# Two-layer token mixer with gated recurrence, differential attention and Fourier branches

A Trainium2 kernel in raw Bass, and a series of changes to it. Each change is traced through the code, then its result is given.

Every engine loops over two layers, and each layer multiplies activations by 128-column weight blocks. The sync queue loads a block into one of two slots of `w_raw`, the gpsimd engine splits it into `w_hi` and `w_lo`, and the tensor engine sums three partial products into PSUM banks 0 to 2, one bank for each tile of 384 tokens. The semaphores `w_split`, `tile_done` and `tile_free` count blocks and order loading, multiplying and evacuation. In the attention heads the query and key blocks are normalised, rotated and split before `scores`. The softmax weights are then transposed and applied to the values through PSUM banks 6 and 7, which the tensor and scalar engines take in turn, each by its own `ring` count.

## The inputs

The reference program's inputs, by name, type and shape:

~~~text
x_prompt: float32 [1, 128, 1024]
x_sample: float32 [1, 1024, 1024]
c: float32 [1, 1024]
cache_diff_k: float32 [1, 2, 128, 4, 2, 64]
cache_diff_v: float32 [1, 2, 128, 4, 128]
state_hgrn: float32 [1, 2, 2, 4, 128, 128]
c_ctx: float32 [1024]
ada_w: float32 [2, 1024, 3072]
ada_b: float32 [2, 3072]
norm_g: float32 [2, 1024]
w_in: float32 [2, 1024, 8704]
hgrn_lb: float32 [2, 2, 512]
hgrn_norm_g: float32 [2, 512]
diff_qn_g: float32 [2, 64]
diff_kn_g: float32 [2, 64]
diff_lambda: float32 [2, 4, 64]
diff_subln_g: float32 [2, 128]
w_branch_a: float32 [2, 512, 1024]
w_branch_b: float32 [2, 512, 1024]
w_branch_c: float32 [2, 512, 1024]
w_out: float32 [2, 1024, 1024]
~~~

## The kernel

This version passes the check below. Parts that the changes do not touch are left out, as marked.

~~~python
from contextlib import ExitStack
import math
import numpy as np
import concourse.bass as bass
from concourse import mybir
F32 = mybir.dt.float32
F32R = mybir.dt.float32r
U8 = mybir.dt.uint8
ALU = mybir.AluOpType
ACT = mybir.ActivationFunctionType
AX = mybir.AxisListType
P = 128
D_MODEL = 1024
DEPTH = 2
T_LAT = 1024
T_CTX = 128
T = T_LAT + T_CTX
GRID_W = 64
EPS = 1e-6
HEADS = 4
DH_B = 64
ROPE_BASE = 10000.0
KD = D_MODEL // P
TILE = 384
NT = T // TILE
CH = T // P
CL = T_LAT // P
CTX = CL
LEVELS = 7
KEYS = T
A0, ZA0, B0, ZB0, MA0, MB0, C0, ZC0, MC0, O0, NBLK = 0, 16, 20, 32, 36, 52, 68, 72, 76, 92, 100
IDENT, ONES, HEAD_ONES, ROT = range(4)
MASKS = 5
PC_LB = 0
PC_NG = PC_LB + DEPTH * 2 * HEADS
PC_HG = PC_NG + DEPTH * KD
PC_QN = PC_HG + DEPTH * HEADS
PC_KN = PC_QN + DEPTH
PC_SG = PC_KN + DEPTH
PC_AB = PC_SG + DEPTH
PC_LAM = PC_AB + DEPTH * 3 * KD
PC_C = PC_LAM + DEPTH * 4 * DH_B
PC_LI = PC_C + KD * 2
PC_ALL = PC_LI + DEPTH
def mixer_kernel(nc, x_in, w_full, w_half, ada_w, params, squares, masks, rope, dft_t, dft_c,
                 cache_k, cache_v, state_in, x_out, k_out, v_out, state_out):
    x_keep = nc.dram_tensor("x_keep", (KD, P, T), F32).ap()
    UNIT = 4 * T
# ... lines 49 to 55 left out
    def at(name, shape, dtype, offset):
        assert offset % 4 == 0
        return nc.alloc_sbuf_tensor_at(name, shape, dtype, offset=offset, align_bytes=4)
# ... lines 59 to 61 left out
    X = at("X", [P, KD, T], F32, off_x)
# ... lines 63 to 86 left out
    SPACE = nc.sbuf_usable_end - off_s
# ... lines 88 to 146 left out
    with ctx:
        ps = ctx.enter_context(nc.psum_tensor("ps", [P, 8, 512], F32))
        def sem(name):
            return ctx.enter_context(nc.semaphore(name))
# ... lines 151 to 189 left out
        UNITS = len(units)
        unit_at = {u: i for i, u in enumerate(units)}
        uses = [sum(1 for i in range(UNITS) if i % 5 == b) for b in range(5)]
        def both_ways(pair, c, half):
            base = pair[:, c * P:c * P + 1]
            return bass.AP(base.tensor, base.offset, [base.ap[0], [2 * half, P // (2 * half)],
                                                      [T + half, 2], [1, half]])
        def alone(eng, semaphore, value, semaphore2=None, value2=None):
            eng.wait_ge(semaphore, value)
            if semaphore2 is not None:
                eng.wait_ge(semaphore2, value2)
            eng.sem_inc(passed, 1)
        @block.sync
        def _(sp):
            def fetch(n, slot, src, cols):
                sp.wait_ge(w_split, n)
                sp.dma_start(w_raw[:, slot, 0:cols], src).then_inc(w_loaded[slot], 16)
            with sp.Fori(0, DEPTH) as l:
                def fulls(first, count, at_n):
                    with sp.Fori(0, count // 2) as i:
                        for s in range(2):
                            fetch(l * NBLK + (i * 2 + (at_n + s)), s, w_full[l, i * 2 + (first + s)], KD * P)
                def merges(first, half, at_n):
                    with sp.Fori(0, KD) as j:
                        fetch(l * NBLK + (j * 2 + at_n), 0, w_full[l, j + first], KD * P)
                        fetch(l * NBLK + (j * 2 + at_n + 1), 1, w_half[l, j + half], 4 * P)
# ... lines 216 to 222 left out
        def _(pool):
            pool.sem_inc(w_split, 1)
            def split(n, slot, kt):
                alone(pool, w_loaded[slot], n * 8 + (16 - 8 * slot), tile_done[NT - 1], n)
                raw = w_raw[:, slot, 0:kt * P].rearrange("p (k c) -> p k c", k=kt)
                pool.tensor_copy(w_hi[:, slot, 0:kt, :], raw).then_inc(w_hi_done, 1)
                pool.wait_ge(w_hi_done, n + 1)
                pool.tensor_tensor(w_lo[:, slot, 0:kt, :], raw, w_hi[:, slot, 0:kt, :].bitcast(F32),
                                   ALU.subtract).then_inc(w_split, 1)
            with pool.Fori(0, DEPTH) as l:
                def fulls(count, at_n):
                    with pool.Fori(0, count // 2) as i:
                        for s in range(2):
                            split(l * NBLK + (i * 2 + (at_n + s)), s, KD)
                def merges(at_n):
                    with pool.Fori(0, KD) as j:
                        split(l * NBLK + (j * 2 + at_n), 0, KD)
                        split(l * NBLK + (j * 2 + at_n + 1), 1, 4)
# ... lines 241 to 247 left out
        def _(pe):
            for t in range(NT):
                pe.sem_inc(tile_done[t], 1)
            def product(slot, t, k, kt, hi, lo):
                cols = slice(t * TILE, (t + 1) * TILE)
                for i, (w, r) in enumerate(((w_hi, hi), (w_lo, hi), (w_hi, lo))):
                    mm = pe.matmul(ps[:, t, 0:TILE], w[:, slot, k, :], r[:, k, cols],
                                   start=(k == 0 and i == 0), stop=(k == kt - 1 and i == 2))
                return mm
            def project(n, slot, kt=KD, hi=h_hi, lo=h_lo, tiles=range(NT)):
                if tiles[0] == 0:
                    pe.wait_ge(w_split, n + 2)
                for t in tiles:
                    pe.wait_ge(tile_free[t], n)
                    for k in range(kt):
                        mm = product(slot, t, k, kt, hi, lo)
                    mm.then_inc(tile_done[t], 1)
            def project_as_split(n, slot, his, los):
                pe.wait_ge(w_split, n + 2)
                for t in range(NT):
                    pe.wait_ge(tile_free[t], n)
                for k in range(KD):
                    pe.wait_ge(his, l * KD + (k + 1))
                    pe.wait_ge(los, l * KD + (k + 1))
                    for t in range(NT):
                        mm = product(slot, t, k, KD, h_hi, h_lo)
                        if k == KD - 1:
                            mm.then_inc(tile_done[t], 1)
# ... lines 276 to 294 left out
            with pe.Fori(0, DEPTH) as l:
# ... lines 296 to 301 left out
                with pe.Fori(0, HEADS) as h:
# ... lines 303 to 307 left out
                    for i, (kind, lev, g) in enumerate(units):
# ... lines 309 to 329 left out
                        for c in range(3 * g, 3 * g + 3):
# ... lines 331 to 347 left out
                            else:
                                last = c == CTX
                                mm = pe.matmul(o, a_v[:, c, :], a_at[:, cs], start=True, stop=last)
                                if not last:
                                    pe.matmul(o, a_sf[:, c, :], a_qf[:, cs], start=False, stop=False)
                                    mm = pe.matmul(o, a_sb[:, c, :], a_qb[:, cs], start=False, stop=True)
                        mm.then_inc(a_mm, 1)
                def tails(n_first, count0, normed):
                    for s in range(HEADS):
                        if normed:
                            for t in range(NT):
                                pe.wait_ge(z_sq_s, l * 24 + (count0 + 3 * s + t + 1))
                                if s:
                                    pe.wait_ge(z_rs_s, l * 24 + (count0 + 3 * s))
                                pe.matmul(ps[:, 3 + t, 0:TILE], ones, z_sq[:, s % 2, t * TILE:(t + 1) * TILE],
                                          start=True, stop=True).then_inc(z_sum, 1)
                        project(l * NBLK + (n_first + s), s % 2)
                tails(ZA0, 0, True)
                with pe.Fori(0, HEADS // 2) as hp:
                    for hh in range(2):
                        a = l * HEADS + (hp * 2 + hh)
                        n0 = l * NBLK + (hp * 6 + (B0 + 3 * hh))
                        project(n0, hh % 2)
                        project(n0 + 1, (hh + 1) % 2)
                        for m, (sq, banks) in enumerate(((b_sq, (3, 4, 5)), (b_sq2, (6, 7, 3)))):
                            for t in range(NT):
                                pe.wait_ge(b_raw_s, a * 6 + (3 * m + t + 1))
                                if m and banks[t] == 3:
                                    pe.wait_ge(b_rs_s, a * 6 + 1)
                                pe.matmul(ps[:, banks[t], 0:TILE], head_ones, sq[:, t * TILE:(t + 1) * TILE],
                                          start=True, stop=True).then_inc(b_sum, 1)
                        project(n0 + 2, hh % 2, tiles=(0,))
                        for m in range(2):
                            pe.wait_ge(b_rs_s, a * 6 + (3 if m == 0 else 5))
                            pe.wait_ge(b_qn, a * 2 + (m + 1))
                            for i in range(2):
                                pe.matmul(ps[:, 4 + 2 * m + i, :], rot_m, b_n[:, m, i * 512:(i + 1) * 512],
                                          start=True, stop=True).then_inc(b_rot, 1)
                        project(n0 + 2, hh % 2, tiles=(1, 2))
                        pe.wait_ge(b_vt_s, a + 1)
                        for g in range(3):
                            for c in range(3 * g, 3 * g + 3):
                                mm = pe.transpose(ps[:, g, (c % 3) * P:(c % 3 + 1) * P],
                                                  b_vt[:, c * P:(c + 1) * P], ident)
                            mm.then_inc(b_vtr, 1)
                        pe.wait_ge(b_lo, a + 1)
                        pe.wait_ge(b_hi, a * 3 + 3)
                        pe.wait_ge(b_cache, 32 * a + 32)
                        pe.wait_ge(b_vtok, a * 3 + 3)
                        ring = 0
                        def ring_bank():
                            nonlocal ring
                            ring += 1
                            return ps[:, 6 + (ring - 1) % 2]
                        def transposed(i, g):
                            if g == 0:
                                pe.wait_ge(b_w, a * CH + (i + 1))
                            if ring > 1:
                                pe.wait_ge(b_ev, a * 30 + (ring - 1))
                            o = ring_bank()
                            for c in range(1 if i == CTX else 3):
                                kt = 3 * g + c
                                mm = pe.transpose(o[:, c * P:(c + 1) * P],
                                                  b_p[i % 3][:, 0, kt * P:(kt + 1) * P], ident)
                            mm.then_inc(b_tr, 1)
                        def values(i):
                            pe.wait_ge(b_ev, a * 30 + ring)
                            o = ring_bank()
                            wide = P if i == CTX else 2 * P
                            for kt in range(1 if i == CTX else CH):
                                vt = CH if i == CTX else kt
                                mm = pe.matmul(o[:, 0:wide], b_v[:, vt, :], b_wt[:, kt, 0:wide],
                                               start=(kt == 0), stop=(kt == CH - 1 or i == CTX))
                            mm.then_inc(b_tr, 1)
                        def scores(i, m):
                            if i:
                                pe.wait_ge(b_exp, a * 18 + (2 * i + m - 1))
                            rows = slice(m * DH_B, (m + 1) * DH_B)
                            qs = slice(i * P, (i + 1) * P)
                            for t in range(1 if i == CTX else NT):
                                ks = slice(T, T + P) if i == CTX else slice(t * TILE, (t + 1) * TILE)
                                o = ps[:, 3 * m + t, 0:ks.stop - ks.start]
                                pe.matmul(o, b_qs[:, m, qs], b_kh[:, m, ks], start=True, stop=False)
                                mm = pe.matmul(o, b_qs[rows, m, qs], b_kl[rows, ks], start=False, stop=True)
                            mm.then_inc(b_sc, 1)
                        for i in range(CH):
                            scores(i, 0)
                            if i % 2 == 0 and i >= 4:
                                values(i - 3)
                            if i >= 2:
                                transposed(i - 2, 0)
                                transposed(i - 2, 1)
                            scores(i, 1)
                            if i >= 2:
                                transposed(i - 2, 2)
                        for g in range(3):
                            transposed(CTX - 1, g)
                        values(CTX - 1)
                        transposed(CTX, 0)
                        values(CTX)
                        assert ring == 30
                tails(ZB0, 12, True)
                def merge(n_first, order):
                    with pe.Fori(0, KD) as j:
                        n = l * NBLK + (j * 2 + n_first)
                        project(n, 0)
                        pe.wait_ge(y_lo_s, l * 12 + 4 * (order + 1))
                        pe.wait_ge(y_hi_s, l * 12 + 4 * (order + 1))
                        project(n + 1, 1, 4, y_hi, y_lo)
                merge(MA0, 0)
                merge(MB0, 1)
                with pe.Fori(0, HEADS // 2) as gp:
                    for s in range(2):
                        project(l * NBLK + (gp * 2 + (C0 + s)), s)
                    for s in range(2):
                        g1 = l * HEADS + (gp * 2 + s)
# ... lines 464 to 468 left out
                        for d2 in range(4):
                            pe.wait_ge(c_out, g1 * 3)
                            for dd in range(2):
                                re, im, tab = parts[2 * d2 + dd]
                                o = ps[:, 3 + d2, dd * 256:(dd + 1) * 256]
                                mm = pe.matmul(o, c_z[:, re, :], c_t[:, 0, :], start=True, stop=im is None)
                                if im is not None:
                                    mm = pe.matmul(o, c_z[:, im, :], c_t[:, tab, :], start=False, stop=True)
                            mm.then_inc(c_mm, 1)
                        mm = pe.matmul(ps[:, 7, 0:256], c_u[:, s, T_LAT:T], c_t[:, 0, :], start=True, stop=True)
# ... lines 479 to 492 left out
        def _(act):
# ... lines 494 to 520 left out
            def rstd(out, bank, scale, done):
                act.activation(out, ps[:, bank, 0:TILE], ACT.Ln, bias=epsc[:, 0:1], scale=scale)
                act.drain()
                act.activation(out, out, ACT.Exp, scale=-0.5).then_inc(done, 1)
            with act.Fori(0, DEPTH) as l:
# ... lines 526 to 538 left out
                with act.Fori(0, HEADS) as h:
# ... lines 540 to 543 left out
                    for t in range(NT):
                        act.wait_ge(tile_done[t], n0 + 2)
                        act.activation(a_sig[:, t, :], ps[:, t, 0:TILE], ACT.Sigmoid).then_inc(a_act, 1)
                    for d, (f, kk) in enumerate(((a_ff, a_kf), (a_fb, a_kb))):
                        for t in range(NT):
                            cs = slice(t * TILE, (t + 1) * TILE)
                            act.wait_ge(tile_done[t], n0 + (d + 3))
                            act.activation(f[:, cs], ps[:, t, 0:TILE], ACT.Sigmoid)
                            act.activation(kk[:, cs], ps[:, t, 0:TILE], ACT.Sigmoid, scale=-1.0)\
# ... lines 553 to 555 left out
                    def mix(lev):
                        act.wait_ge(a_kup, a * 8 + lev + 1)
                        if lev >= 2:
                            act.wait_ge(a_mm, a * UNITS + (unit_at["level", lev - 2, 2] + 1))
                        v = lambda x: x.rearrange("p (b two j) -> p b two j", two=2, j=1 << lev)
                        for side, k in enumerate((a_kf, a_kb)):
                            ins = act.activation(v(a_km[:, lev % 2, :])[:, :, side, :],
                                                 v(k)[:, :, side, :], ACT.Copy)
                        ins.then_inc(a_mix, 1)
                    mix(0)
                    for t in range(NT):
                        act.wait_ge(tile_done[t], n0 + 5)
                        act.activation(a_vt[:, t * TILE:(t + 1) * TILE], ps[:, t, 0:TILE], ACT.Copy)\
                           .then_inc(tile_free[t], 1)
                    act.drain()
                    act.sem_inc(a_vt_s, 1)
                    for i, (kind, lev, g) in enumerate(units):
# ... lines 573 to 575 left out
                        if kind in ("vtok", "ktf", "ktb"):
                            act.wait_ge(a_mm, a * UNITS + (i + 1))
                            dst = {"vtok": a_v, "ktf": a_ktf, "ktb": a_ktb}[kind]
                            act.activation(dst[:, 3 * g:3 * g + 3, :], src3, ACT.Copy)\
                               .then_inc(a_vtok if kind == "vtok" else a_kt_s, 1)
                        if kind == "level" and g == 0 and lev + 1 < LEVELS:
                            mix(lev + 1)
# ... lines 583 to 603 left out
                def tails(n_first, count0, src0, normed):
                    def squares(s):
                        for t in range(NT):
                            cs = slice(t * TILE, (t + 1) * TILE)
                            act.activation(z_sq[:, s % 2, cs], X[:, src0 + s, cs], ACT.Square)\
                               .then_inc(z_sq_s, 1)
                    act.drain()
                    if normed:
                        squares(0)
                    for s in range(HEADS):
                        if normed:
                            act.preload_act_table_set("natural_log_exp_and_others")
                        if s >= 2:
                            act.wait_ge(z_done, l * 12 + (count0 // 3 + s - 1))
                        if normed:
                            for t in range(NT):
                                act.wait_ge(z_sum, l * 24 + (count0 + 3 * s + t + 1))
                                rstd(z_rs[:, s % 2, t * TILE:(t + 1) * TILE], 3 + t, 1.0 / P, z_rs_s)
                            if s + 1 < HEADS:
                                squares(s + 1)
                        for t in range(NT):
                            act.wait_ge(tile_done[t], l * NBLK + (n_first + s + 2))
                            act.activation(z_sz[:, s % 2, t * TILE:(t + 1) * TILE], ps[:, t, 0:TILE],
                                           ACT.Silu).then_inc(tile_free[t], 1)
                        act.drain()
                        act.sem_inc(z_act, 1)
                tails(ZA0, 0, 0, True)
                act.preload_act_table_set("natural_log_exp_and_others")
                act.wait_ge(z_done, l * 12 + 4)
                with act.Fori(0, HEADS // 2) as hp:
                    for hh in range(2):
                        h = hp * 2 + hh
                        a = l * HEADS + (hp * 2 + hh)
                        n0 = l * NBLK + (hp * 6 + (B0 + 3 * hh))
                        act.dma_start(b_rope[:, :, :], rope).then_inc(rope_in, 16)
                        act.dma_start(b_k[:, T_LAT:T], cache_k[l, h]).then_inc(b_cache, 16)
                        act.dma_start(b_v[:, CL, :], cache_v[l, h]).then_inc(b_cache, 16)
                        for m, (raw, sq) in enumerate(((b_raw, b_sq), (b_raw2, b_sq2))):
                            for t in range(NT):
                                cs = slice(t * TILE, (t + 1) * TILE)
                                act.wait_ge(tile_done[t], n0 + (m + 2))
                                act.activation(sq[:, cs], ps[:, t, 0:TILE], ACT.Square).then_inc(b_raw_s, 1)
                                act.activation(raw[:, cs], ps[:, t, 0:TILE], ACT.Copy).then_inc(tile_free[t], 1)
                        for m, (rs, banks) in enumerate(((b_rs, (3, 4, 5)), (b_rs2, (6, 7, 3)))):
                            for t in range(NT):
                                act.wait_ge(b_sum, a * 6 + (3 * m + t + 1))
                                rstd(rs[:, t * TILE:(t + 1) * TILE], banks[t], 1.0 / DH_B, b_rs_s)
                        own = [slice(m * DH_B, (m + 1) * DH_B) for m in range(2)]
                        def value_tile(t):
                            act.wait_ge(tile_done[t], n0 + 4)
                            act.activation(b_vt[:, t * TILE:(t + 1) * TILE], ps[:, t, 0:TILE], ACT.Copy)\
                               .then_inc(tile_free[t], 1)
                        value_tile(0)
                        act.wait_ge(b_qk, a * 2 + 1)
                        for m in range(2):
                            ins = act.activation(b_qs[own[m], m, :], b_q[own[m], :], ACT.Copy)
                        ins.then_inc(b_hi, 1)
                        value_tile(1)
                        act.wait_ge(b_cache, 32 * a + 32)
                        act.wait_ge(b_qk, a * 2 + 2)
                        for m in range(2):
                            ins = act.activation(b_kh[own[m], m, :], b_k[own[m], :], ACT.Copy)
                        ins.then_inc(b_hi, 1)
                        value_tile(2)
                        act.drain()
                        act.sem_inc(b_vt_s, 1)
                        for m in range(2):
                            ins = act.activation(b_kh[own[1 - m], m, :], b_k[own[m], :], ACT.Copy)
                        ins.then_inc(b_hi, 1)
                        act.wait_ge(b_qn, a * 2 + 2)
                        act.dma_start(k_out[l, h], b_n[:, 1, T_LAT:T]).then_inc(b_kv_out, 16)
                        act.dma_start(v_out[l, h], b_vt[:, T_LAT:T]).then_inc(b_kv_out, 16)
                        for g in range(3):
                            act.wait_ge(b_vtr, a * 3 + (g + 1))
                            src = ps[:, g, 0:TILE].rearrange("p (c t) -> p c t", c=3)
                            if g < 2:
                                act.activation(b_v[:, 3 * g:3 * g + 3, :], src, ACT.Copy).then_inc(b_vtok, 1)
                            else:
                                act.activation(b_v[:, 6:8, :], src[:, 0:2, :], ACT.Copy)
                                act.activation(b_v[:, CH, :], src[:, 2, :], ACT.Copy)
                                act.drain()
                                act.sem_inc(b_vtok, 1)
                        act.wait_ge(b_kv_out, 32 * a + 32)
                        ring = 0
                        def weights_read(i, g):
                            nonlocal ring
                            act.wait_ge(b_tr, a * 30 + (ring + 1))
                            half, k = (i % 2) * P, 1 if i == CTX else 3
                            act.activation(b_wt[:, 3 * g:3 * g + k, half:half + P],
                                           ps[:, 6 + ring % 2, 0:k * P].rearrange("p (c t) -> p c t", c=k),
                                           ACT.Copy).then_inc(b_ev, 1)
                            ring += 1
                        def values_read(i):
                            nonlocal ring
                            first, wide = (i * P, P) if i == CTX else ((i - 1) * P, 2 * P)
                            alone(act, b_tr, a * 30 + (ring + 1))
                            act.activation(X[:, hp * 2 + (4 + hh), first:first + wide],
                                           ps[:, 6 + ring % 2, 0:wide], ACT.Copy).then_inc(b_ev, 1)
                            ring += 1
                        def exponentials(i, m):
                            act.wait_ge(b_max, a * 18 + (2 * i + m + 1))
                            if i == CTX:
                                src, dst = ps[:, 3 * m, 0:P], b_p[i % 3][:, m, 0:P]
                            else:
                                src = ps[:, 3 * m:3 * m + 3, 0:TILE]
                                dst = b_p[i % 3][:, m, :].rearrange("p (a b) -> p a b", a=NT)
                            act.activation(dst, src, ACT.Exp, bias=stat[:, i % 3, m:m + 1],
                                           accum_out=stat[:, i % 3, 2 + m:3 + m]).then_inc(b_exp, 1)
                        for i in range(CH):
                            exponentials(i, 0)
                            if i % 2 == 0 and i >= 4:
                                values_read(i - 3)
                            if i >= 2:
                                for g in range(3):
                                    weights_read(i - 2, g)
                            exponentials(i, 1)
                        for g in range(3):
                            weights_read(CTX - 1, g)
                        values_read(CTX - 1)
                        weights_read(CTX, 0)
                        values_read(CTX)
                tails(ZB0, 12, 4, True)
                def split_y(src, order):
                    act.wait_ge(z_done, l * 12 + (8, 8, 12)[order])
                    for k in range(HEADS):
                        act.activation(y_hi[:, k, :], src[:, k, :], ACT.Copy).then_inc(y_hi_s, 1)
                def merge(n_first, order):
                    with act.Fori(0, KD) as j:
                        n = l * NBLK + (j * 2 + n_first)
                        for t in range(NT):
                            act.wait_ge(tile_done[t], n + 2)
                            act.wait_ge(m_done, l * 72 + (j * 3 + 24 * order))
                            act.activation(m_g[:, t, :], ps[:, t, 0:TILE], ACT.Sigmoid).then_inc(tile_free[t], 1)
                        act.drain()
                        act.sem_inc(m_gate, 1)
                split_y(X, 0)
                merge(MA0, 0)
# ... lines 741 to 747 left out
                with act.Fori(0, HEADS // 2) as gp:
# ... lines 749 to 756 left out
                    for s in range(2):
# ... lines 758 to 762 left out
                        act.wait_ge(c_mm, g1 * 5 + 5)
                        act.activation(c_ri[:, CTX, :], ps[:, 7, 0:256], ACT.Copy).then_inc(c_ri_s, 1)
                        for q in range(2):
                            dst = yb[:, gp * 2 + s, 0:T_LAT].rearrange("p (c d) -> p d c", d=8)[:, 4 * q:4 * q + 4, :]
# ... lines 767 to 790 left out
        def _(dve):
# ... lines 792 to 797 left out
            for l in range(DEPTH):
                ins = dve.tensor_tensor(lbt[:, l, :, :], lbp[:, l], lbt[:, 2, :, :], ALU.subtract)
            ins.then_inc(lb_sub, 1)
            lp = par[:, PC_LAM:PC_LAM + DEPTH * 4 * DH_B].rearrange("p (l a c) -> p l a c", l=DEPTH, a=4)
            for l in range(DEPTH):
# ... lines 803 to 838 left out
            SEGMENTS = ((0, T_LAT, 0), (T_LAT, T, 1))
            with dve.Fori(0, DEPTH) as l:
                dve.wait_ge(n_rs_s, l * NT + NT)
                for k in range(KD):
# ... lines 843 to 846 left out
                    for lo_, hi_, which in SEGMENTS:
                        ins = dve.tensor_scalar(n_h[:, k % 2, lo_:hi_], n_t[:, k % 2, lo_:hi_],
                                                amul[:, l, k, which:which + 1], mod[:, l, k, which:which + 1],
                                                ALU.mult, ALU.add)
                    ins.then_inc(n_aff, 1)
                    dve.wait_ge(n_hi, l * KD + (k + 1))
                    dve.tensor_tensor(h_lo[:, k, :], n_h[:, k % 2, :], h_hi[:, k, :].bitcast(F32),
                                      ALU.subtract).then_inc(n_lo, 1)
                with dve.Fori(0, HEADS) as h:
                    a = l * HEADS + h
# ... lines 857 to 860 left out
                    for d, (f, kk) in enumerate(((a_ff, a_kf), (a_fb, a_kb))):
                        dve.wait_ge(a_act, a * 5 + (d + 4))
                        ins = dve.tensor_scalar(kk[:, :], kk[:, :], oml[:, l, d, bass.ds(h, 1)], None, ALU.mult)
                        if d:
                            ins.then_inc(a_kup, 1)
                        dve.tensor_scalar(f[:, :], f[:, :], oml[:, l, d, bass.ds(h, 1)], lbv[:, l, d, bass.ds(h, 1)],
                                          ALU.mult, ALU.add)
# ... lines 868 to 871 left out
                    def sides(x, lev):
                        v = x[:, :].rearrange("p (b two j) -> p b two j", two=2, j=1 << lev)
                        return v[:, :, 0, :], v[:, :, 1, :]
                    def k_up(lev):
                        dve.wait_ge(a_mix, a * LEVELS + (lev + 1))
                        shape = (P, T >> (lev + 1), 1 << lev)
                        (f_l, f_r), (b_l, b_r) = sides(a_ff, lev), sides(a_fb, lev)
                        k_l, k_r = sides(a_kf, lev)[0], sides(a_kb, lev)[1]
                        dve.tensor_tensor(k_l, k_l, f_r[:, :, 0:1].broadcast_to(shape), ALU.mult)
                        dve.tensor_tensor(k_r, k_r, b_l[:, :, 0:1].broadcast_to(shape), ALU.mult)\
                           .then_inc(a_kup, 1)
# ... lines 883 to 894 left out
                    def masked(kind, lev, g, table):
                        i = unit_at[kind, lev, g]
                        alone(dve, a_mm, a * UNITS + (i + 1))
                        dve.copy_predicated(
                            a_at[:, g * TILE:(g + 1) * TILE].rearrange("p (c t) -> p c t", c=3),
                            mask[:, table, :].unsqueeze(1).broadcast_to((P, 3, P)),
                            ps[:, 3 + i % 5, 0:TILE].rearrange("p (c t) -> p c t", c=3))\
                           .then_inc(a_free[i % 5], 1)
# ... lines 903 to 919 left out
                    for g in range(3):
# ... lines 921 to 930 left out
                        dve.drain()
                        dve.sem_inc(a_free[i % 5], 1)
                    for g in range(3):
                        i = unit_at["ub", 0, g]
# ... lines 935 to 942 left out
                    for g in range(3):
                        dve.sem_inc(a_free[banks[g] - 3], 1)
                    dve.sem_inc(a_st, 1)
                    dve.sem_inc(a_fin_s, 1)
                def tails(src, src0, dst, count0, gain):
                    for s in range(HEADS):
                        o, y = src[:, src0 + s, :], dst[:, s, :]
                        if gain is not None:
                            dve.wait_ge(z_rs_s, l * 24 + (count0 * 3 + 3 * s + 3))
                            g = (par[:, bass.ds(l * HEADS + (PC_HG + s), 1)] if gain == "a"
                                 else gsub[:, bass.ds(l, 1)])
                            dve.scalar_tensor_tensor(y, o, g, z_rs[:, s % 2, :], ALU.mult, ALU.mult)
                            dve.drain()
                            o = y
                        dve.wait_ge(z_act, l * 12 + (count0 + s + 1))
                        dve.tensor_tensor(y, o, z_sz[:, s % 2, :], ALU.mult).then_inc(z_done, 1)
                tails(X, 0, X, 0, "a")
                with dve.Fori(0, HEADS // 2) as hp:
                    for hh in range(2):
                        a = l * HEADS + (hp * 2 + hh)
                        for m, (raw, rs, dst) in enumerate(((b_raw, b_rs, b_q), (b_raw2, b_rs2, b_k))):
                            gain = gq[:, bass.ds(l, 1)] if m == 0 else par[:, bass.ds(l + PC_KN, 1)]
                            dve.wait_ge(b_rs_s, a * 6 + (3 * m + 3))
                            dve.scalar_tensor_tensor(b_n[:, m, :], raw[:, :], gain, rs[:, :],
                                                     ALU.mult, ALU.mult).then_inc(b_qn, 1)
                            dve.drain()
                            if m == 0:
                                dve.wait_ge(rope_in, a * 16 + 16)
                            dve.tensor_tensor(dst[:, 0:T_LAT], b_n[:, m, 0:T_LAT], b_rope[:, 0, :], ALU.mult)
                            ctx_at = T_LAT if m == 0 else T
                            dve.tensor_copy(dst[:, ctx_at:ctx_at + P], b_n[:, m, T_LAT:T])
                        for m, dst in enumerate((b_q, b_k)):
                            dve.wait_ge(b_rot, a * 4 + (2 * m + 2))
                            dve.tensor_tensor(b_rc[:, :].rearrange("p (a b) -> p a b", a=2),
                                              ps[:, 4 + 2 * m:6 + 2 * m, :],
                                              b_rope[:, 1, :].rearrange("p (a b) -> p a b", a=2), ALU.mult)
                            dve.drain()
                            dve.tensor_tensor(dst[:, 0:T_LAT], dst[:, 0:T_LAT], b_rc[:, :], ALU.add)\
                               .then_inc(b_qk, 1)
                            dve.drain()
                        halves = [slice(x * DH_B, (x + 1) * DH_B) for x in range(2)]
                        dve.wait_ge(b_hi, a * 3 + 1)
                        for m in range(2):
                            dve.tensor_tensor(b_qs[halves[1 - m], m, :], b_q[halves[m], :],
                                              b_qs[halves[m], m, :].bitcast(F32), ALU.subtract)
                        dve.wait_ge(b_hi, a * 3 + 2)
                        for m in range(2):
                            ins = dve.tensor_tensor(b_kl[halves[m], :], b_k[halves[m], :],
                                                    b_kh[halves[m], m, :].bitcast(F32), ALU.subtract)
                        ins.then_inc(b_lo, 1)
                        def greatest(i, m):
                            dve.wait_ge(b_sc, a * 18 + (2 * i + m + 1))
                            src = ps[:, 3 * m, 0:P] if i == CTX else ps[:, 3 * m:3 * m + 3, 0:TILE]
                            dve.tensor_reduce(stat[:, i % 3, m:m + 1], src, AX.X if i == CTX else AX.XY,
                                              ALU.max, negate=True).then_inc(b_max, 1)
                        def weights(i):
                            e, p, wide = i % 3, b_p[i % 3], P if i == CTX else T
                            dve.wait_ge(b_exp, a * 18 + (2 * i + 2))
                            dve.reciprocal(stat[:, e, 4:6], stat[:, e, 2:4])
                            dve.drain()
                            dve.tensor_tensor(stat[:, e, 6:7], stat[:, e, 5:6], lam_n[:, bass.ds(l, 1)], ALU.mult)
                            dve.tensor_scalar(p[:, 0, 0:wide], p[:, 0, 0:wide], stat[:, e, 4:5], None, ALU.mult)
                            dve.drain()
                            dve.scalar_tensor_tensor(p[:, 0, 0:wide], p[:, 1, 0:wide], stat[:, e, 6:7],
                                                     p[:, 0, 0:wide], ALU.mult, ALU.add).then_inc(b_w, 1)
                        for i in range(CH):
# ... lines 1009 to 1011 left out
                            greatest(i, 1)
                        weights(CTX)
                tails(X, 4, yb, 4, "b")
                def split_y(src, order):
                    for k in range(HEADS):
                        dve.wait_ge(y_hi_s, l * 12 + (4 * order + k + 1))
                        dve.tensor_tensor(y_lo[:, k, :], src[:, k, :], y_hi[:, k, :].bitcast(F32),
                                          ALU.subtract).then_inc(y_lo_s, 1)
                def merge(n_first, order):
                    with dve.Fori(0, KD) as j:
# ... lines 1022 to 1044 left out
                R = math.sqrt(0.5)
# ... lines 1046 to 1072 left out
                for k in range(KD):
                    dve.wait_ge(o_hi, l * KD + (k + 1))
                    dve.tensor_tensor(h_lo[:, k, :], X[:, k, :], h_hi[:, k, :].bitcast(F32),
                                      ALU.subtract).then_inc(o_lo, 1)
                alone(dve, o_xin, l * 16 + 16)
                with dve.Fori(0, KD) as j:
                    n = l * NBLK + (j + O0)
                    for t in range(NT):
                        dve.wait_ge(tile_done[t], n + 2)
                        for lo_, hi_, which in SEGMENTS:
# ... lines 1083 to 1085 left out
                            ins = dve.scalar_tensor_tensor(
                                X[:, j, lo_:hi_], ps[:, t, lo_ - t * TILE:hi_ - t * TILE],
                                mod[:, l, j + 2 * KD, which:which + 1], X[:, j, lo_:hi_], ALU.mult, ALU.add)
                        ins.then_inc(tile_free[t], 1)
                    dve.drain()
                    dve.sem_inc(o_res, 1)
                dve.drain()
def square_constants():
    ident = np.eye(P, dtype=np.float32)
    ones = np.ones((P, P), np.float32)
    head_ones = np.kron(np.eye(2), np.ones((DH_B, DH_B))).astype(np.float32)
    rot = np.zeros((P, P), np.float32)
    nf = DH_B // 4
    for b in range(0, P, 2 * nf):
        for i in range(nf):
            rot[b + nf + i, b + i] = -1.0
            rot[b + i, b + nf + i] = 1.0
    return np.ascontiguousarray(np.stack([ident, ones, head_ones, rot], axis=1))
def level_masks():
    s, t = np.meshgrid(np.arange(P), np.arange(P), indexing="ij")
    out = []
    for lev in range(MASKS):
        half = 1 << lev
        same = (s // (2 * half)) == (t // (2 * half))
        out.append(same & (s // half != t // half))
    out.append(s == t)
    return np.ascontiguousarray(np.stack(out, axis=1).astype(np.float32))
def rope_tables():
    nf = DH_B // 4
    inv = (np.float32(ROPE_BASE) ** (-np.arange(nf, dtype=np.float32) / np.float32(nf))).astype(np.float32)
    tok = np.arange(T_LAT)
    row, colm = (tok // GRID_W).astype(np.float32), (tok % GRID_W).astype(np.float32)
    ang = np.concatenate([row[None, :] * inv[:, None]] * 2 + [colm[None, :] * inv[:, None]] * 2, axis=0)
    ang = np.concatenate([ang, ang], axis=0)
    return np.ascontiguousarray(np.stack([np.cos(ang), np.sin(ang)], axis=1).astype(np.float32))
def dft_tables():
    k = np.arange(P)
    ang = 2 * np.pi * np.outer(k, k) / P
    c, s = np.cos(ang), np.sin(ang)
    t = np.stack([np.concatenate([c, -s], 1), np.concatenate([s, c], 1), np.concatenate([-s, -c], 1)], axis=1)
    cc = np.zeros((P, 2, CH, P))
    for d in range(8):
        th = 2 * np.pi * np.outer(k, 8 * k + d) / T_LAT
        cc[:, 0, d], cc[:, 1, d] = np.cos(th), np.sin(th)
    cc[:, :, 0:8] /= math.sqrt(T_LAT * P)
    cc[:, 0, CTX], cc[:, 1, CTX] = c / P, s / P
    return np.ascontiguousarray(t.astype(np.float32)), np.ascontiguousarray(cc.astype(np.float32))
def blocks_of(w, n_k):
    L, _, n = w.shape
    w = w.reshape(L, n_k, P, n // P, P)
    return w.transpose(0, 3, 2, 1, 4).reshape(L, n // P, P, n_k * P)
def kernel(x_prompt, x_sample, c, cache_diff_k, cache_diff_v, state_hgrn, c_ctx, ada_w, ada_b, norm_g,
# ... lines 1138 to 1141 left out
    L = DEPTH
# ... lines 1143 to 1145 left out
    def heads(*which):
        return np.stack([sec(i) for i in which], axis=2).reshape(L, 4 * len(which), P, KD * P)
# ... lines 1148 to 1175 left out
    for name, v in ins.items():
        v = np.ascontiguousarray(v)
        arrays["in_" + name] = v
        args.append(nc.dram_tensor("in_" + name, v.shape, mybir.dt.from_np(v.dtype), kind="ExternalInput").ap())
    for name, shape in outs.items():
        args.append(nc.dram_tensor("out_" + name, shape, F32, kind="ExternalOutput").ap())
# ... lines 1182 to 1191 left out
~~~

## The check

Each version is built for the chip and then run in the instruction-level simulator with its race detector on. The run must end, and the outputs must be finite and agree with the reference within bounds. A version can fail by a data race (a PSUM bank conflict among them), a semaphore race, a deadlock, NaN or inf, wrong values, a read of memory that it has not written, or a refusal by the build. The simulator fills memory that was never written with NaN and refuses most reads of bytes that still belong to an earlier tile.

## Change 1, to the kernel above

~~~diff
--- before.py
+++ after.py
@@ -376,14 +376,14 @@
                                     pe.wait_ge(b_rs_s, a * 6 + 1)
                                 pe.matmul(ps[:, banks[t], 0:TILE], head_ones, sq[:, t * TILE:(t + 1) * TILE],
                                           start=True, stop=True).then_inc(b_sum, 1)
-                        project(n0 + 2, hh % 2, tiles=(0,))
+                        project(n0 + 2, hh % 2, tiles=(0, 1))
                         for m in range(2):
                             pe.wait_ge(b_rs_s, a * 6 + (3 if m == 0 else 5))
                             pe.wait_ge(b_qn, a * 2 + (m + 1))
                             for i in range(2):
                                 pe.matmul(ps[:, 4 + 2 * m + i, :], rot_m, b_n[:, m, i * 512:(i + 1) * 512],
                                           start=True, stop=True).then_inc(b_rot, 1)
-                        project(n0 + 2, hh % 2, tiles=(1, 2))
+                        project(n0 + 2, hh % 2, tiles=(2,))
                         pe.wait_ge(b_vt_s, a + 1)
                         for g in range(3):
                             for c in range(3 * g, 3 * g + 3):
~~~

The tensor engine now projects token tile 1 of the third head block together with tile 0, ahead of the two rotation products, and leaves only tile 2 after them. Two things are to be checked: whether the wait on `tile_free[1]` can be met before any `b_rot` increment of that head, and whether the weight slot stays unreplaced until tile 2 has been projected.

`project` waits on `tile_free[t]` at its block number, here n0 + 2. `tile_free[1]` is raised once per block, and the scalar engine's `raw` copies of blocks n0 and n0 + 1 bring it to n0 + 2. The later copy waits for `tile_done[1]` at n0 + 3, which `project(n0 + 1, (hh + 1) % 2)` gives, because `tile_done` starts at 1. Both copies stand before the `rstd` calls, so the wait needs no `b_rot`. The rotations write banks 4 to 7, and bank 1 keeps its tile until `value_tile(1)`; the transposes that overwrite it wait for `b_vt_s`.

Block n0 + 2 lies in slot `hh % 2`, and the next block of that slot is n0 + 4. Its `split` waits for `tile_done[NT - 1]` at n0 + 4. That count is 1 plus n0 + 3 finished blocks, and the tile 2 matmul of block n0 + 2 supplies the last one. The Trainium skill's page "TensorE: Matmul & The Clock Gate" has matmuls complete in program order, so tiles 0 and 1 are finished by then too.

Verdict: it passes the check.

Result: the version passed the check.

## Change 2, on top of change 1

~~~diff
--- before.py
+++ after.py
@@ -376,8 +376,8 @@
                                     pe.wait_ge(b_rs_s, a * 6 + 1)
                                 pe.matmul(ps[:, banks[t], 0:TILE], head_ones, sq[:, t * TILE:(t + 1) * TILE],
                                           start=True, stop=True).then_inc(b_sum, 1)
-                        project(n0 + 2, hh % 2, tiles=(0, 1))
                         for m in range(2):
+                            project(n0 + 2, hh % 2, tiles=(m,))
                             pe.wait_ge(b_rs_s, a * 6 + (3 if m == 0 else 5))
                             pe.wait_ge(b_qn, a * 2 + (m + 1))
                             for i in range(2):
@@ -442,8 +442,8 @@
                                 transposed(i - 2, 2)
                         for g in range(3):
                             transposed(CTX - 1, g)
+                        transposed(CTX, 0)
                         values(CTX - 1)
-                        transposed(CTX, 0)
                         values(CTX)
                         assert ring == 30
                 tails(ZB0, 12, True)
@@ -628,8 +628,9 @@
                         act.drain()
                         act.sem_inc(z_act, 1)
                 tails(ZA0, 0, 0, True)
+                act.wait_ge(z_done, l * 12 + 4)
+                act.dma_start(b_rope[:, :, :], rope).then_inc(rope_in, 16)
                 act.preload_act_table_set("natural_log_exp_and_others")
-                act.wait_ge(z_done, l * 12 + 4)
                 with act.Fori(0, HEADS // 2) as hp:
                     for hh in range(2):
                         h = hp * 2 + hh
@@ -665,11 +666,11 @@
                             ins = act.activation(b_kh[own[m], m, :], b_k[own[m], :], ACT.Copy)
                         ins.then_inc(b_hi, 1)
                         value_tile(2)
-                        act.drain()
-                        act.sem_inc(b_vt_s, 1)
                         for m in range(2):
                             ins = act.activation(b_kh[own[1 - m], m, :], b_k[own[m], :], ACT.Copy)
                         ins.then_inc(b_hi, 1)
+                        act.drain()
+                        act.sem_inc(b_vt_s, 1)
                         act.wait_ge(b_qn, a * 2 + 2)
                         act.dma_start(k_out[l, h], b_n[:, 1, T_LAT:T]).then_inc(b_kv_out, 16)
                         act.dma_start(v_out[l, h], b_vt[:, T_LAT:T]).then_inc(b_kv_out, 16)
@@ -980,15 +981,15 @@
                             dve.tensor_tensor(dst[:, 0:T_LAT], dst[:, 0:T_LAT], b_rc[:, :], ALU.add)\
                                .then_inc(b_qk, 1)
                             dve.drain()
-                        halves = [slice(x * DH_B, (x + 1) * DH_B) for x in range(2)]
-                        dve.wait_ge(b_hi, a * 3 + 1)
-                        for m in range(2):
-                            dve.tensor_tensor(b_qs[halves[1 - m], m, :], b_q[halves[m], :],
-                                              b_qs[halves[m], m, :].bitcast(F32), ALU.subtract)
-                        dve.wait_ge(b_hi, a * 3 + 2)
-                        for m in range(2):
-                            ins = dve.tensor_tensor(b_kl[halves[m], :], b_k[halves[m], :],
-                                                    b_kh[halves[m], m, :].bitcast(F32), ALU.subtract)
+                            dve.wait_ge(b_hi, a * 3 + (m + 1))
+                            for mp in range(2):
+                                mine, other = (slice(x * DH_B, (x + 1) * DH_B) for x in (mp, 1 - mp))
+                                if m == 0:
+                                    dve.tensor_tensor(b_qs[other, mp, :], b_q[mine, :],
+                                                      b_qs[mine, mp, :].bitcast(F32), ALU.subtract)
+                                else:
+                                    ins = dve.tensor_tensor(b_kl[mine, :], b_k[mine, :],
+                                                            b_kh[mine, mp, :].bitcast(F32), ALU.subtract)
                         ins.then_inc(b_lo, 1)
                         def greatest(i, m):
                             dve.wait_ge(b_sc, a * 18 + (2 * i + m + 1))
~~~

The change reorders projections, `b_vt_s`, the remainder subtractions and the closing `transposed`/`values` calls, and adds a `b_rope` load per layer. Two things are to be checked: whether each wait on `rope_in` guarantees that no load of `b_rope` is still writing what is read, and whether the tensor and scalar engines take the `ring` banks in the same order.

The scalar engine issues `act.dma_start(b_rope[:, :, :], rope).then_inc(rope_in, 16)` behind `act.wait_ge(z_done, l * 12 + 4)`, and again as the first instruction of the head loop. Between them stand only the table preload and loop headers; nothing waits on `rope_in`. Both loads write all of `b_rope`. The Trainium skill's page "DMA: Bandwidth & Descriptors" says one queue does not order two transfers; only a wait on the first one's semaphore does. The second load therefore races with the first. Both bring the same table, so on a chip this pair alone would leave the right bytes.

The vector engine's wait also lags behind the loads: for a = 0 it asks for 16, which the layer load can supply while the head's load is in flight. That wait follows `b_rs_s`, raised after both loads are issued.

In the ring, counted from 0, use 27 is now `transposed(CTX, 0)` in bank 7, where the scalar engine runs `values_read(CTX - 1)`. This second mismatch comes only at the head's end.

Verdict: it fails with a data race.

Result: the version failed with a data race.

~~~text
RaceCondition: Single-core race (core 0)
WRITE(b_rope_107) without proper synchronization with prior op WRITE(b_rope_107) that updates rope_in to 16, but this WRITE only waited on rope_in >= 0. Both are SDMA packets (numbered per (queue, engine) ring, over the whole run, in the order their producers registered them): prior is packets on HWDGE queue of Activation (qActDynamicHW) engines 0,1,2,3,4,5,6,7,8,9,10,11,12,13,14,15 (#33 on engine 0); current is packets on HWDGE queue of Activation (qActDynamicHW) engines 0,1,2,3,4,5,6,7,8,9,10,11,12,13,14,15 (#34 on engine 0): same ring (engine 0), but no packet from #33 up to (not including) [cut]
[cut]
~~~

## Change 3, on top of change 1

~~~diff
--- before.py
+++ after.py
@@ -376,8 +376,8 @@
                                     pe.wait_ge(b_rs_s, a * 6 + 1)
                                 pe.matmul(ps[:, banks[t], 0:TILE], head_ones, sq[:, t * TILE:(t + 1) * TILE],
                                           start=True, stop=True).then_inc(b_sum, 1)
-                        project(n0 + 2, hh % 2, tiles=(0, 1))
                         for m in range(2):
+                            project(n0 + 2, hh % 2, tiles=(m,))
                             pe.wait_ge(b_rs_s, a * 6 + (3 if m == 0 else 5))
                             pe.wait_ge(b_qn, a * 2 + (m + 1))
                             for i in range(2):
@@ -665,11 +665,11 @@
                             ins = act.activation(b_kh[own[m], m, :], b_k[own[m], :], ACT.Copy)
                         ins.then_inc(b_hi, 1)
                         value_tile(2)
-                        act.drain()
-                        act.sem_inc(b_vt_s, 1)
                         for m in range(2):
                             ins = act.activation(b_kh[own[1 - m], m, :], b_k[own[m], :], ACT.Copy)
                         ins.then_inc(b_hi, 1)
+                        act.drain()
+                        act.sem_inc(b_vt_s, 1)
                         act.wait_ge(b_qn, a * 2 + 2)
                         act.dma_start(k_out[l, h], b_n[:, 1, T_LAT:T]).then_inc(b_kv_out, 16)
                         act.dma_start(v_out[l, h], b_vt[:, T_LAT:T]).then_inc(b_kv_out, 16)
@@ -980,15 +980,15 @@
                             dve.tensor_tensor(dst[:, 0:T_LAT], dst[:, 0:T_LAT], b_rc[:, :], ALU.add)\
                                .then_inc(b_qk, 1)
                             dve.drain()
-                        halves = [slice(x * DH_B, (x + 1) * DH_B) for x in range(2)]
-                        dve.wait_ge(b_hi, a * 3 + 1)
-                        for m in range(2):
-                            dve.tensor_tensor(b_qs[halves[1 - m], m, :], b_q[halves[m], :],
-                                              b_qs[halves[m], m, :].bitcast(F32), ALU.subtract)
-                        dve.wait_ge(b_hi, a * 3 + 2)
-                        for m in range(2):
-                            ins = dve.tensor_tensor(b_kl[halves[m], :], b_k[halves[m], :],
-                                                    b_kh[halves[m], m, :].bitcast(F32), ALU.subtract)
+                            dve.wait_ge(b_hi, a * 3 + (m + 1))
+                            for mp in range(2):
+                                mine, other = (slice(x * DH_B, (x + 1) * DH_B) for x in (mp, 1 - mp))
+                                if m == 0:
+                                    dve.tensor_tensor(b_qs[other, mp, :], b_q[mine, :],
+                                                      b_qs[mine, mp, :].bitcast(F32), ALU.subtract)
+                                else:
+                                    ins = dve.tensor_tensor(b_kl[mine, :], b_k[mine, :],
+                                                            b_kh[mine, mp, :].bitcast(F32), ALU.subtract)
                         ins.then_inc(b_lo, 1)
                         def greatest(i, m):
                             dve.wait_ge(b_sc, a * 18 + (2 * i + m + 1))
~~~

The change puts tiles 0 and 1 each before one rotation, signals `b_vt_s` after the last `b_kh` copies, and moves the remainder subtractions into the rotation loop. Two things are to be checked: whether the waits on `b_hi`, `b_qk`, `b_rot` and `tile_done` form no cycle, and whether `b_lo` still covers every write to `b_qs` and `b_kl` that `scores` reads.

The tensor engine runs tile 0, rotation 0, tile 1, rotation 1, tile 2. The tiles wait for `tile_free` at n0 + 2, from the `raw` copies; the rotations wait for `b_rs_s` and `b_qn`, all raised before the vector engine's rotation loop. For m = 0 the chain is tile 0 and `b_rot` 4a + 2, `b_qk` 2a + 1, then the `b_qs` copies with `b_hi` 3a + 1. For m = 1, `value_tile(1)` needs only tile 1, issued before rotation 1; `b_rot` 4a + 4, `b_qk` 2a + 2 and `b_hi` 3a + 2 follow. Nothing in these chains waits for tile 2 or `b_vt_s`, so no circle closes.

`b_lo` sits on the subtraction with m = 1 and mp = 1, the last of four. The two `b_qs[other, mp, :]` writes precede both `dve.drain()` lines of m = 1. The mp = 0 write of `b_kl` starts at partition 0 and its successor at 64; by the Trainium skill's page "VectorE: DVE Perf Modes", such a change of quadrant holds the successor until earlier instructions finish. `scores` stands behind `b_lo` and `b_hi` 3a + 3.

Verdict: it passes the check.

Result: the version passed the check.

## Change 4, on top of change 3

~~~diff
--- before.py
+++ after.py
@@ -719,8 +719,8 @@
                             exponentials(i, 1)
                         for g in range(3):
                             weights_read(CTX - 1, g)
+                        weights_read(CTX, 0)
                         values_read(CTX - 1)
-                        weights_read(CTX, 0)
                         values_read(CTX)
                 tails(ZB0, 12, 4, True)
                 def split_y(src, order):
@@ -957,6 +957,7 @@
                         dve.wait_ge(z_act, l * 12 + (count0 + s + 1))
                         dve.tensor_tensor(y, o, z_sz[:, s % 2, :], ALU.mult).then_inc(z_done, 1)
                 tails(X, 0, X, 0, "a")
+                alone(dve, rope_in, l * 16 + 16)
                 with dve.Fori(0, HEADS // 2) as hp:
                     for hh in range(2):
                         a = l * HEADS + (hp * 2 + hh)
~~~

The scalar engine now calls `weights_read(CTX, 0)` before `values_read(CTX - 1)`, and the vector engine waits on `rope_in` before its head loop. Two things are to be checked: whether the value `l * 16 + 16` is reached without work that lies behind that wait, and whether the scalar engine's `ring` order matches the order in which the tensor engine fills the banks.

`tails(X, 0, X, 0, "a")` raises `z_done` four times before the vector engine reaches `alone(dve, rope_in, l * 16 + 16)`. The scalar engine issues the layer's first `b_rope` load behind `act.wait_ge(z_done, l * 12 + 4)`, so that load does not need the new wait to pass. Each head's load adds 16: layer 0 asks for 16, its first load, and layer 1 asks for 32 when layer 0 has already given 64. The per-head wait at `a * 16 + 16` remains.

Counted from 0, the tensor engine's loop takes ring uses 0 to 23 and `transposed(CTX - 1, g)` takes 24 to 26. Then `values(CTX - 1)` is use 27 in bank 7, `transposed(CTX, 0)` use 28 in bank 6, and `values(CTX)` use 29 in bank 7.

At use 27 the scalar engine now runs `weights_read(CTX, 0)`, which copies chunk 6's attention output into `b_wt`. At use 28 `values_read(CTX - 1)` copies transposed weights into tokens 768 to 1023 of `X`. `values(CTX)` then multiplies by the wrong `b_wt`. The waits on `b_tr` and `b_ev` count uses only, so all pass, and the values are wrong.

Verdict: it gives wrong values.

Result: the version gave wrong values.

~~~text
output 0 (1, 128, 1024): relative error 1.032e+00 (under 2e-2 is asked for); farthest at (0, 126, 667): 108.5515365600586 for -14.343238830566406
output 1 (1, 1024, 1024): relative error 4.428e-01 (under 2e-2 is asked for); farthest at (0, 847, 37): 81.26349639892578 for -58.21381378173828
output 2 (1, 2, 128, 4, 2, 64): relative error 6.150e-01 (under 2e-2 is asked for); farthest at (0, 1, 110, 2, 0, 54): -5.43752908706665 for 8.406984329223633
output 3 (1, 2, 128, 4, 128): relative error 6.134e-01 (under 2e-2 is asked for); farthest at (0, 1, 73, 3, 74): -7.0398125648498535 for 6.865728378295898
output 4 (1, 2, 2, 4, 128, 128): relative error 5.143e-01 (under 2e-2 is asked for); farthest at (0, 1, 0, 2, 96, 127): -7.615605354309082 for 6.707612991333008
~~~
